# A change to a kernel

A Trainium2 kernel in raw Bass. Each change is traced through the code before it is run; then its result is given, and at the end why.

## The inputs

From the reference program:

~~~python
D_MODEL = 1024
BATCH = 1
SEQ = 1024
DEPTH = 2
CTX_LEN = 256
GRID_W = 64
ROPE_BASE = 10000.0
Q_BLOCK = 128
RMS_EPS = 1e-6
LN_EPS = 1e-5
A_WIDTH = 512
A_KERNEL = 31
B_HEADS = 4
B_HEAD_DIM = 64
B_V_DIM = 2 * B_HEAD_DIM
B_QK_COLS = B_HEADS * 2 * B_HEAD_DIM
B_WIDTH = B_HEADS * B_V_DIM
AB_IN = 2 * A_WIDTH + 2 * B_QK_COLS + B_WIDTH
AB_OUT = A_WIDTH + B_WIDTH
C_HEADS = 16
C_NOPE = 64
C_ROPE = 32
C_V = 64
C_Q_RANK = 768
C_KV_RANK = 256
C_IN = C_Q_RANK + C_KV_RANK + C_ROPE
FFN_HIDDEN = 2816
FFN_KERNEL = 3
N_EVEN = (DEPTH + 1) // 2
N_ODD = DEPTH // 2
kernel_name = 'hybrid_conv_diffattn_mla_dit_trunk'
_drawn_inputs = setup_inputs
def setup_inputs(seed: int = 0) -> dict:
    key = jax.random.key(seed)
    ks = iter(jax.random.split(key, 40))
    def nrm(shape, scale):
        return jax.random.normal(next(ks), shape, jnp.float32) * scale
    def gain(shape):
        return 1.0 + nrm(shape, 0.05)
    D = D_MODEL
    F = FFN_HIDDEN
    return {
        'x': nrm((BATCH, SEQ, D), 1.0),
        'c': nrm((BATCH, D), 1.0),
        'ctx': nrm((BATCH, CTX_LEN, D), 1.0),
        'c_ctx': nrm((D,), 1.0),
        'ada_w': nrm((DEPTH, D, 6 * D), 0.5 * D ** -0.5),
        'ada_b': nrm((DEPTH, 6 * D), 0.02),
        'norm_mix_pre': gain((DEPTH, D)),
        'norm_mix_post': gain((DEPTH, D)),
        'norm_ffn_pre': gain((DEPTH, D)),
        'norm_ffn_post': gain((DEPTH, D)),
        'ffn_w_up': nrm((DEPTH, D, 2 * F), D ** -0.5),
        'ffn_conv_w': nrm((DEPTH, FFN_KERNEL, F), FFN_KERNEL ** -0.5),
        'ffn_conv_b': nrm((DEPTH, F), 0.02),
        'ffn_w_down': nrm((DEPTH, F, D), F ** -0.5),
        'ab_w_in': nrm((N_EVEN, D, AB_IN), D ** -0.5),
        'a_conv_w': nrm((N_EVEN, A_KERNEL, A_WIDTH), A_KERNEL ** -0.5),
        'a_conv_b': nrm((N_EVEN, A_WIDTH), 0.02),
        'a_ln_g': gain((N_EVEN, A_WIDTH)),
        'a_ln_b': nrm((N_EVEN, A_WIDTH), 0.02),
        'b_lambda': nrm((N_EVEN, 4, B_HEAD_DIM), 0.1),
        'b_subln': gain((N_EVEN, B_V_DIM)),
        'ab_w_out': nrm((N_EVEN, AB_OUT, D), AB_OUT ** -0.5),
        'c_w_in': nrm((N_ODD, D, C_IN), D ** -0.5),
        'c_q_norm': gain((N_ODD, C_Q_RANK)),
        'c_kv_norm': gain((N_ODD, C_KV_RANK)),
        'c_w_uq': nrm((N_ODD, C_Q_RANK, C_HEADS * (C_NOPE + C_ROPE)), C_Q_RANK ** -0.5),
        'c_w_ukv': nrm((N_ODD, C_KV_RANK, C_HEADS * (C_NOPE + C_V)), C_KV_RANK ** -0.5),
        'c_w_out': nrm((N_ODD, C_HEADS * C_V, D), (C_HEADS * C_V) ** -0.5),
    }
def setup_inputs(seed=0):
    import zlib
    import numpy as np
    out = dict(_drawn_inputs(seed))
    spreads = {}
    factors = {'norm_mix_pre': 3.671,
     'norm_ffn_post': 2.856,
     'ffn_conv_b': 7.992,
     'a_conv_b': 7.653,
     'a_ln_g': 5.226,
     'a_ln_b': 8.0,
     'b_lambda': 7.274,
     'b_subln': 3.791,
     'c_q_norm': 8.0,
     'c_kv_norm': 3.805}
    for name, (base, spread) in spreads.items():
        noise = np.random.default_rng([zlib.crc32(name.encode()), seed]).standard_normal(out[name].shape)
        drawn = base * np.exp(spread * noise) if base else spread * noise
        out[name] = jnp.asarray(drawn.astype(out[name].dtype))
    for name, factor in factors.items():
        out[name] = (out[name] * factor).astype(out[name].dtype)
    return out
~~~

## The kernel

This version passes the check below. Parts that the changes do not touch are left out, as marked.

~~~python
import math
from collections import namedtuple
from contextlib import ExitStack, contextmanager
import numpy as np
import concourse.bass as bass
from concourse import mybir
F32 = mybir.dt.float32
F32R = mybir.dt.float32r
ALU = mybir.AluOpType
ACT = mybir.ActivationFunctionType
AX = mybir.AxisListType
P = 128
BANK = 512
# ... lines 14 to 16 left out
SEQ = 1024
CTX = 256
T = SEQ + CTX
XT = SEQ // P
# ... lines 21 to 30 left out
C_HEADS = 16
C_NOPE = 64
C_ROPE = 32
C_V = 64
# ... lines 35 to 43 left out
    def __init__(self, sem, ahead=0, step=1):
        self.sem, self.ahead, self.step = sem, ahead, step
# ... lines 46 to 59 left out
def exact_product(pe, out, a_hi, a_lo, b_hi, b_lo, first, last):
    pe.matmul(out, a_hi, b_hi, start=first, stop=False)
    pe.matmul(out, a_hi, b_lo, start=False, stop=False)
    return pe.matmul(out, a_lo, b_hi, start=False, stop=last)
# ... lines 64 to 72 left out
        def sb(label, shape):
            return ctx.enter_context(nc.sbuf_tensor(f"{name}_{label}", shape, F32))
        self.s, self.silu, self.mod, self.ada_w, self.ada_b = s, silu, mod, ada_w, ada_b
        self.first, self.groups, self.width, self.ks, self.ring = first, groups, width, ks, ring
# ... lines 77 to 79 left out
        self.bias = sb("ada_b", [P, 2, width])
        self.rows = sb("mod_rows", [P, 2, width])
# ... lines 82 to 90 left out
        g, part = divmod(n, self.pieces)
# ... lines 92 to 94 left out
        src = self.ada_w[layer].rearrange("(k p) n -> p k n", p=P)
# ... lines 96 to 106 left out
    def product(self, pe, n):
        s = self.s
        g, part = divmod(n, self.pieces)
        pe.wait_ge(self.ada_in[n % self.ring].sem, 16 * (n // self.ring + 1))
        if part == 0 and g:
            pe.wait_ge(s.row_done.sem, g)
        for k in range(self.ks):
            row_block = part * self.ks + k
            for j in range(self.TILES):
                mm = pe.matmul(self.ps(g)[j * BLOCK:(j + 1) * BLOCK, :], self.silu[:, row_block, :],
                               self.w[:, n % self.ring, k, j * self.width:(j + 1) * self.width],
                               start=row_block == 0, stop=row_block == KD - 1)
        mm.then_inc(s.ada_read.sem, 1)
# ... lines 120 to 183 left out
        def sb(label, shape, dt=F32):
            return ctx.enter_context(nc.sbuf_tensor(f"{name}_{label}", shape, dt))
        self.s, self.post, self.pre, self.kinds, self.ident = s, post, pre, kinds, ident
        self.turns = turns
# ... lines 188 to 193 left out
        self.rows = sb("rows", [P, kinds * (3 if post and pre else 1 if post else 2), D])
# ... lines 195 to 369 left out
    chunks = token_chunks(T)
# ... lines 371 to 381 left out
        def sb(label, shape, dt=F32):
            return ctx.enter_context(nc.sbuf_tensor(f"ab_{label}", shape, dt))
# ... lines 384 to 395 left out
        part = sb("part", [P, SEQ])
# ... lines 397 to 458 left out
            def rounded(i, j):
                act.wait_ge(s.sum_done.sem, 2 * i + j + 1)
                act.activation(qk_hi[:, j, :], qk_t[:, j, :], ACT.Copy).then_inc(s.qk_hi_done.sem, 1)
# ... lines 462 to 542 left out
            def rest(i, j):
                dve.wait_ge(s.qk_hi_done.sem, 2 * i + j + 1)
                dve.tensor_tensor(qk_t[:, j, :].bitcast(F32R), qk_t[:, j, :], qk_hi[:, j, :].bitcast(F32), ALU.subtract)\
                   .then_inc(s.qk_lo_done.sem, 1)
# ... lines 547 to 643 left out
            def turned(i, j):
                n = i * 2 + j
                pe.wait_ge(s.copied.sem, n + 1)
                if n:
                    pe.wait_ge(s.sin_part.sem, n)
                for c in range(2):
                    mm = pe.matmul(turn_ps[:, c, :], turn[:, :], qk_t[:, j, c * BANK:(c + 1) * BANK],
                                   start=True, stop=True)
                mm.then_inc(s.turned.sem, 1)
# ... lines 653 to 680 left out
        self.w, self.hi, self.lo = w, hi, lo
        self.width = w.shape[1]
# ... lines 683 to 698 left out
def ffn(nc, name, tokens, h_hi, h_lo, y_sum, w_up, conv_w, conv_b, w_down, residual=None, following=None):
    chunks = token_chunks(tokens)
# ... lines 701 to 710 left out
        def sb(label, shape, dt=F32):
            return ctx.enter_context(nc.sbuf_tensor(f"{name}_{label}", shape, dt))
# ... lines 713 to 907 left out
            def product(kind, bank, full, used, tile, piece):
                pe.wait_ge(s.w_ready, piece + 1)
                for c, (a, n) in enumerate(chunks):
                    if not (isinstance(tile, int) and tile == 0):
                        pe.wait_ge(used, (tile - 1) * NC + (c + 1))
                    for k in range(KD):
                        w = slice(k * P, (k + 1) * P)
                        mm = exact_product(pe, bank[:, c, 0:n], w_hi[:, kind, w], w_lo[:, kind, w],
                                           h_hi[:, k, a:a + n], h_lo[:, k, a:a + n],
                                           k == 0, k == KD - 1)
                    mm.then_inc(full, 1)
# ... lines 919 to 941 left out
        self.turned, self.product = [], []
# ... lines 943 to 952 left out
        self.turns = n - len(self.product)
def diff_attention(nc, o_heads, qk, v_rows, lam_vecs, ident, silu, mod, ada_w, ada_b, ada_first):
    KT = T // P
    UNITS = [(u, 0) for u in range(XT)] + [(u, XT) for u in range(XT, TT)]
    NU = len(UNITS)
    ALL = B_HEADS * NU
    PAIRS = NU // QP
    chunks = token_chunks(T)
# ... lines 961 to 963 left out
        first = unit(n)[1]
# ... lines 965 to 974 left out
    turn_fills, product_fill, ada_fill, released = [], [], [], []
# ... lines 976 to 988 left out
    with ExitStack() as ctx:
        def sb(label, shape, dt=F32):
            return ctx.enter_context(nc.sbuf_tensor(f"da_{label}", shape, dt))
        q_st = sb("q_stacked", [P, 2, 2, T], F32R)
        k_hi = sb("k_hi", [P, 2, 2, T], F32R)
        k_lo = sb("k_lo", [P, 2, 2, T], F32R)
# ... lines 995 to 997 left out
        pt = sb("pt", [P, 2, KT + 1, QP * P])
        o_t = sb("o", [P, 2, QP * P])
# ... lines 1000 to 1003 left out
        s_ps = ctx.enter_context(nc.psum_tensor("da_scores", [P, 2, 3 * BANK], F32))
        t_ps = ctx.enter_context(nc.psum_tensor("da_turned", [P, 2, BANK], F32))
# ... lines 1006 to 1009 left out
        qk_in, v_in = [s.qk0_in, s.qk1_in], [s.v0_in, s.v1_in]
# ... lines 1011 to 1014 left out
        NEG_MAX, SUMS, INVERSE, FACTOR = 0, 2, 4, 6
# ... lines 1016 to 1071 left out
            def turn_copy(n):
                pair, cols = n // QP, slice(n % QP * P, (n % QP + 1) * P)
                if n % QP == 0 and pair >= 2:
                    act.wait_ge(s.o_out.sem, pair - 1)
                for f, group in zip(turn_fills[n], groups(n)):
                    act.wait_ge(s.t_full.sem, released[f][1])
                    last = group[-1] + (2 if group[-1] == KT - 1 else 1)
                    act.activation(pt[:, pair % 2, group[0]:last, cols],
                                   t_ps[:, f % 2, 0:(last - group[0]) * P].rearrange("p (k n) -> p k n", n=P),
                                   ACT.Copy).then_inc(s.t_copied.sem, 1)
# ... lines 1082 to 1119 left out
            def output(pair):
                dve.wait_ge(s.o_full.sem, pair + 1)
                if pair >= 2:
                    dve.wait_ge(o_stored[pair % 2].sem, 16 * (pair // 2))
                dve.tensor_tensor(o_t[:, pair % 2, :], t_ps[:, product_fill[pair] % 2, 0:QP * P], pt[:, pair % 2, KT, :], ALU.mult)\
                   .then_inc(s.o_out.sem, 1)
# ... lines 1126 to 1169 left out
            def turned(n, at):
                f, group = turn_fills[n][at], groups(n)[at]
                if at == 0:
                    pe.wait_ge(s.p_done.sem, n + 1)
                free(f)
                for g, kt in enumerate(group):
                    mm = pe.transpose(t_ps[:, f % 2, g * P:(g + 1) * P], e1[:, n % 3, kt * P:(kt + 1) * P],
                                      ident[:, :])
                if group[-1] == KT - 1:
                    g = len(group)
                    mm = pe.transpose(t_ps[:, f % 2, g * P:(g + 1) * P],
                                      stats[:, n % 4, INVERSE:INVERSE + 1].broadcast_to([P, P]), ident[:, :])
                mm.then_inc(s.t_full.sem, 1)
            def product(pair):
                h, first, f = pair // PAIRS, unit(pair * QP)[1], product_fill[pair]
                if pair % PAIRS == 0:
                    pe.wait_ge(v_in[h % 2].sem, 16 * (h // 2 + 1))
                free(f)
                pe.wait_ge(s.t_copied.sem, copies_before[pair * QP + QP - 1])
                for kt in range(first, KT):
                    mm = pe.matmul(t_ps[:, f % 2, 0:QP * P], v[:, h % 2, kt, :], pt[:, pair % 2, kt, :],
                                   start=kt == first, stop=kt == KT - 1)
                mm.then_inc(s.o_full.sem, 1)
# ... lines 1193 to 1209 left out
    def __init__(self, nc, ctx, name, w_out, raw=None):
        self.w_out = w_out
        self.hi = ctx.enter_context(nc.sbuf_tensor(f"{name}_w_hi", [P, KD, D], F32R))
        self.lo = ctx.enter_context(nc.sbuf_tensor(f"{name}_w_lo", [P, KD, D], F32R))
# ... lines 1214 to 1226 left out
def join_project(nc, y_hi, y_lo, conv_out, o_heads, ln_g, ln_b, subln, w_out, post, pre, x_old, x_new, ident):
    AT = A_WIDTH // P
# ... lines 1229 to 1231 left out
    X, H, F, JUNK = 2, 5, 6, 7
# ... lines 1233 to 1238 left out
    with ExitStack() as ctx:
        def sb(label, shape, dt=F32):
            return ctx.enter_context(nc.sbuf_tensor(f"out0_{label}", shape, dt))
        work = sb("work", [P, 8, D])
        w_hi, w_lo = (sb(f"w_{n}", [P, KD, D], F32R) for n in ("hi", "lo"))
# ... lines 1244 to 1252 left out
        ones = sb("ones", [P, P])
        minus_half = sb("minus_half", [P, NORMS])
        ps = ctx.enter_context(nc.psum_tensor("out0_ps", [P, 2, D], F32))
        turned_ps = ctx.enter_context(nc.psum_tensor("out0_turned", [P, 2, BANK], F32))
# ... lines 1257 to 1266 left out
        w_in = [s.w0_in, s.w1_in, s.w2_in, s.w3_in, s.w4_in, s.w5_in, s.w6_in, s.w7_in]
# ... lines 1268 to 1345 left out
            def spread(t):
                if t >= N:
                    return
                pe.wait_ge(s.rstd_done.sem, t + 1)
                pe.transpose(line_ps, rstd[:, t, B_HEADS:NORMS].broadcast_to([P, P]), ident[:, :])
                for j in range(B_HEADS):
                    mm = pe.transpose(head_ps[:, j * P:(j + 1) * P], rstd[:, t, j:j + 1].broadcast_to([P, P]), ident[:, :])
                mm.then_inc(s.spread.sem, 1)
# ... lines 1354 to 1541 left out
            def rest(t):
                dve.wait_ge(s.h_hi.sem, t + 1)
                dve.tensor_tensor(y_lo[:, :, tokens(t)], work[:, F, :].rearrange("p (k n) -> p k n", n=P),
                                  y_hi[:, :, tokens(t)].bitcast(F32), ALU.subtract).then_inc(s.h_lo.sem, 1)
# ... lines 1546 to 1598 left out
def project_out(nc, name, y_hi, y_lo, tokens, weights, post, pre, x_old, x_new, ident, split_here=False):
    N = tokens // P
    with ExitStack() as ctx:
        w_hi, w_lo = weights.hi, weights.lo
        y = weights.raw
        ps = ctx.enter_context(nc.psum_tensor(f"{name}_ps", [P, 2, D], F32))
# ... lines 1605 to 1660 left out
        def _(dve):
# ... lines 1662 to 1667 left out
            for t in range(N + 2):
# ... lines 1669 to 1672 left out
                if t >= 2:
                    rows = slice((t - 2) * P, (t - 1) * P)
# ... lines 1675 to 1683 left out
def project_latents(nc, y_sum, post, pre, x_old, x_new, w_hi, w_lo, q_gain, kv_gain, cq, ckv, k_pe, ident):
# ... lines 1685 to 1687 left out
    LT = LATENTS // P
    QT = C_Q_RANK // P
    groups = ((0, 4), (4, LT), (LT, LT + 1))
# ... lines 1691 to 1698 left out
    with ExitStack() as ctx:
        def sb(label, shape, dt=F32):
            return ctx.enter_context(nc.sbuf_tensor(f"lat_{label}", shape, dt))
# ... lines 1702 to 1717 left out
        turned = ctx.enter_context(nc.psum_tensor("lat_turned", [P, 2, BANK], F32))
        ps = ctx.enter_context(nc.psum_tensor("lat_ps", [P, 3, BANK], F32))
# ... lines 1720 to 1778 left out
        def _(pe):
# ... lines 1780 to 1786 left out
            def product(t):
                pe.wait_ge(s.h_lo.sem, t + 1)
                if t:
                    pe.wait_ge(s.p_copied.sem, t)
                for b, (a, n) in enumerate(splits):
                    for k in range(KD):
                        mm = exact_product(pe, ps[:, b, 0:n], h_hi[:, t % 2, k, :], h_lo[:, t % 2, k, :],
                                           w_hi[:, k, a:a + n], w_lo[:, k, a:a + n], k == 0, k == KD - 1)
                mm.then_inc(s.p_full.sem, 1)
# ... lines 1796 to 1813 left out
        def _(act):
# ... lines 1815 to 1826 left out
            def modulated(t):
# ... lines 1828 to 1832 left out
                for k in range(KD):
                    ins = act.activation(h[:, k, :], turned[:, k // 4, k % 4 * P:(k % 4 + 1) * P], ACT.Identity,
# ... lines 1835 to 1840 left out
            def copy(t):
# ... lines 1842 to 1844 left out
                for b, (a, n) in enumerate(splits):
                    ins = act.activation(p_t[:, t % 2, a:a + n], ps[:, b, 0:n], ACT.Copy)
                ins.then_inc(s.p_copied.sem, 1)
            def square_latents(t):
                act.wait_ge(s.p_copied.sem, t + 1)
                act.wait_ge(s.pre_squared.sem, min(t + 4, N))
                for j, (a, b) in enumerate(((0, C_Q_RANK), (C_Q_RANK, LATENTS))):
                    if t or j:
                        act.wait_ge(s.p_squared.sem, 2 * t + j)
                    act.activation(junk[:, a:b], p_t[:, t % 2, a:b], ACT.Square,
                                   accum_out=norms[:, j, t:t + 1]).then_inc(s.p_squared.sem, 1)
# ... lines 1856 to 1878 left out
        def _(dve):
# ... lines 1880 to 1906 left out
            def rest(t):
                dve.wait_ge(s.h_hi.sem, t + 1)
                dve.tensor_tensor(h_lo[:, t % 2, :, :], h[:, :, :], h_hi[:, t % 2, :, :].bitcast(F32), ALU.subtract)\
                   .then_inc(s.h_lo.sem, 1)
            def norm_latents(t):
                for j, (a, b) in enumerate(((0, C_Q_RANK), (C_Q_RANK, LATENTS))):
                    dve.wait_ge(s.p_rstd.sem, 2 * t + j + 1)
                    part = p_t[:, t % 2, a:b]
# ... lines 1915 to 1954 left out
FIRST_LOADS = 8
def load_head(sp, h, q, k, q_parts, k_parts, signal):
    for dst, src in ((k[0], k_parts[0]), (q[0], q_parts[0]), (q[1], q_parts[1]), (k[1], k_parts[1])):
        sp.dma_start(dst[0:C_NOPE, :].bitcast(F32), src[h * C_NOPE:(h + 1) * C_NOPE, :]).then_inc(signal, 16)
    first = C_HEADS * C_NOPE + h * C_ROPE
    for dst, src in zip(q, q_parts):
        sp.dma_start(dst[C_NOPE:C_NOPE + C_ROPE, :].bitcast(F32), src[first:first + C_ROPE, :]).then_inc(signal, 16)
def load_positions(sp, k, k_parts, signal):
    for dst, src in zip(k, k_parts):
        sp.dma_start(dst[C_NOPE:C_NOPE + C_ROPE, :].bitcast(F32),
                     src[C_HEADS * C_NOPE:C_HEADS * C_NOPE + C_ROPE, :]).then_inc(signal, 16)
def project_heads(nc, q_parts, k_parts, v_rows, cq, ckv, k_pe, w_uq, w_ukv, cos, sin, turn, q_first, k_first, first_in):
    CK, KK = C_Q_RANK // P, C_KV_RANK // P
    HD = C_NOPE + C_ROPE
# ... lines 1969 to 1983 left out
        return sum(has_rest[m] for m in range(n % 2, n, 2))
    at_pe = [n for n, (kind, _) in enumerate(items) if kind == "pe"]
    with ExitStack() as ctx:
        def sb(label, shape, dt=F32):
            return ctx.enter_context(nc.sbuf_tensor(f"up_{label}", shape, dt))
        cq_hi, cq_lo = (sb(f"cq_{n}", [P, CK, SEQ], F32R) for n in ("hi", "lo"))
        ckv_hi, ckv_lo = (sb(f"ckv_{n}", [P, KK, T], F32R) for n in ("hi", "lo"))
        wkv_hi, wkv_lo = (sb(f"wkv_{n}", [P, KK, 2, C_HEADS * C_V], F32R) for n in ("hi", "lo"))
        wq_hi, wq_lo = (sb(f"wq_{n}", [P, WSLOTS, CK, P], F32R) for n in ("hi", "lo"))
# ... lines 1993 to 1998 left out
        out_hi, out_lo = (sb(f"out_{n}", [P, 2, T], F32R) for n in ("hi", "lo"))
        main_ps = ctx.enter_context(nc.psum_tensor("up_main", [P, 2, 3 * BANK], F32))
# ... lines 2001 to 2005 left out
        x_in, w_in = (s.x0_in, s.x1_in), (s.w0_in, s.w1_in)
        hi_stored, lo_stored = (s.hi0_stored, s.hi1_stored), (s.lo0_stored, s.lo1_stored)
        block = ctx.enter_context(nc.Block())
        def x_half(x, m, slot=None):
# ... lines 2010 to 2028 left out
        def _(sp):
            def latents(m):
                if m >= 2:
                    sp.wait_ge(s.x_split.sem, m - 1)
                src = ckv[m * P:(m + 1) * P, :] if m < KK else cq[(m - KK) * P:(m - KK + 1) * P, :]
                sp.dma_start(x_half(x_raw, m, m % 2), src).then_inc(x_in[m % 2].sem, 16)
            def weights(m):
                if m >= 2:
                    sp.wait_ge(s.w_split.sem, m - 1)
                if m < GROUPS:
                    sp.dma_start(w_raw[:, m % 2, 0:KK * KV_W].rearrange("p (k n) -> p k n", k=KK),
                                 w_ukv.rearrange("(k p) n -> p k n", p=P)[:, :, m * KV_W:(m + 1) * KV_W])\
                      .then_inc(w_in[m % 2].sem, 16)
                else:
                    g = m - GROUPS
                    sp.dma_start(w_raw[:, m % 2, :].rearrange("p (k n) -> p k n", k=CK),
                                 w_uq.rearrange("(k p) n -> p k n", p=P)[:, :, g * Q_W:(g + 1) * Q_W])\
                      .then_inc(w_in[m % 2].sem, 16)
# ... lines 2047 to 2049 left out
            sp.dma_start(pe_t[:, :], k_pe).then_inc(s.pe_in.sem, 16)
# ... lines 2051 to 2068 left out
        def _(pe):
            def turned(g):
                pe.wait_ge(s.q_copied.sem, g + 1)
                if g:
                    pe.wait_ge(s.q_step.sem, 2 * g)
                for a, n in q_chunks:
                    mm = pe.matmul(turn_ps[:, a:a + n], turn[:, :], q_t[:, g % 2, a:a + n], start=True, stop=True)
                mm.then_inc(s.q_turned.sem, 1)
# ... lines 2077 to 2086 left out
            for n, (kind, j) in enumerate(items):
# ... lines 2088 to 2099 left out
                elif kind == "kpe":
                    pe.wait_ge(s.pe_in.sem, 16)
# ... lines 2102 to 2104 left out
                elif kind == "v":
                    pe.wait_ge(s.w_split.sem, GROUPS)
                    rows = slice(j * P, (j + 1) * P)
# ... lines 2108 to 2125 left out
        def _(act):
            def latents(m):
                act.wait_ge(x_in[m % 2].sem, 16 * (m // 2 + 1))
                act.activation(x_half((ckv_hi, cq_hi), m), x_half(x_raw, m, m % 2), ACT.Copy).then_inc(s.x_hi.sem, 1)
            def kv_weights(m):
                act.wait_ge(w_in[m % 2].sem, 16 * (m // 2 + 1))
                for k in range(KK):
                    ins = act.activation(kv_half(wkv_hi, m, k), kv_raw(m, k), ACT.Copy)
                ins.then_inc(s.w_hi.sem, 1)
            def q_weights(m):
                g = m // 3
                act.wait_ge(w_in[g % 2].sem, 16 * ((GROUPS + g) // 2 + 1))
                act.activation(q_half(wq_hi, m), q_raw(m), ACT.Copy).then_inc(s.tile_hi.sem, 1)
# ... lines 2139 to 2143 left out
            def rounded(n, src, width, rows=P, scale=1.0):
                room(n)
                act.activation(out_hi[0:rows, n % 2, 0:width], src, ACT.Copy, scale=scale).then_inc(s.hi_done.sem, 1)
# ... lines 2147 to 2150 left out
            for n, (kind, j) in enumerate(items):
                src = main_ps[:, n % 2, :]
# ... lines 2153 to 2184 left out
        def _(dve):
            def latents(m):
                dve.wait_ge(s.x_hi.sem, m + 1)
                dve.tensor_tensor(x_half((ckv_lo, cq_lo), m), x_half(x_raw, m, m % 2),
                                  x_half((ckv_hi, cq_hi), m).bitcast(F32), ALU.subtract).then_inc(s.x_split.sem, 1)
            def kv_weights(m):
                dve.wait_ge(s.w_hi.sem, m + 1)
                for k in range(KK):
                    ins = dve.tensor_tensor(kv_half(wkv_lo, m, k), kv_raw(m, k), kv_half(wkv_hi, m, k).bitcast(F32),
                                            ALU.subtract)
                ins.then_inc(s.w_split.sem, 1)
# ... lines 2196 to 2210 left out
            for n, (kind, j) in enumerate(items):
                src = main_ps[:, n % 2, :]
                out = out_lo[:, n % 2, :]
                hi = out_hi[:, n % 2, :].bitcast(F32)
# ... lines 2215 to 2239 left out
                else:
                    m = tile_of(kind, j)
                    if m % 3 == 1:
                        g = m // 3
                        turned = q_t[:, g % 2, 0:SEQ]
# ... lines 2245 to 2247 left out
                        dve.tensor_tensor(turned, turned, cos_t[:, :], ALU.mult).then_inc(s.q_step.sem, 1)
                        dve.wait_ge(s.q_step.sem, 2 * g + 2)
                        dve.tensor_tensor(turned, turned, sin_part[:, :], ALU.add).then_inc(s.q_sum.sem, 1)
# ... lines 2251 to 2262 left out
        def _(pool):
            for n, (kind, j) in enumerate(items):
                hi, lo = (x[:, n % 2, :].bitcast(F32) for x in (out_hi, out_lo))
                pool.wait_ge(s.hi_done.sem, n + 1)
                if kind == "v":
                    pool.dma_start(v_rows[j * P:(j + 1) * P, :], hi[:, 0:C_HEADS * C_V])\
                        .then_inc(hi_stored[n % 2].sem, 16)
                    continue
                if kind in ("k", "kpe"):
                    dst, width = k_parts, T
                    first, rows = (j * P, P) if kind == "k" else (C_HEADS * C_NOPE, C_ROPE)
                else:
                    dst, width, rows = q_parts, SEQ, P
                    first = j * P if kind == "nope" else C_HEADS * C_NOPE + j * P
                pool.dma_start(dst[0][first:first + rows, :], hi[0:rows, 0:width]).then_inc(hi_stored[n % 2].sem, 16)
                pool.wait_ge(s.lo_done.sem, rests(n))
                pool.dma_start(dst[1][first:first + rows, :], lo[0:rows, 0:width]).then_inc(lo_stored[n % 2].sem, 16)
            for m in range(2):
                pool.wait_ge(hi_stored[m].sem, 16 * len(range(m, N, 2)))
                pool.wait_ge(lo_stored[m].sem, 16 * sum(has_rest[m::2]))
# ... lines 2283 to 2340 stand in the diff
            load_positions(sp, ks[1], k_parts, s.pe_in.sem)
            head(1)
            values(1)
            for h in range(2, C_HEADS):
                head(h)
                values(h)
                if h == 4:
                    for k in range(KD):
                        sp.dma_start(w_raw[:, k, :], w_out[k * P:(k + 1) * P, :]).then_inc(s.w_in.sem, 16)
# ... lines 2350 to 2534 stand in the diff
          "c_kv_norm", "c_w_uq", "c_w_ukv", "c_w_out"]
def trunk(nc, i, consts, ropes, out):
    def scratch(label, *shape):
        return nc.dram_tensor(f"scratch_{label}", list(shape), F32, kind="Internal").ap()
    mod = scratch("mod", 2, 2 * 6 * D)
    conv_out = scratch("conv", A_WIDTH, T)
    qk = [scratch(f"qk_{part}", 4 * B_HEADS * B_DIM, T) for part in ("hi", "lo")]
    v_rows = scratch("v", T, A_WIDTH)
    def mods(layer, part, kinds=2):
        first = (layer * 6 + part) * D
        return [mod[r, first:first + D] for r in range(kinds)]
    x = i.x[0]
    ctx_rows = i.ctx[0]
    with ExitStack() as ctx:
        def sb(label, shape, dt=F32):
            return ctx.enter_context(nc.sbuf_tensor(label, shape, dt))
        ident, turn_a, turn_c = (sb(n, [P, P]) for n in ("ident", "turn_a", "turn_c"))
# ... lines 2552 to 2567 left out
            return lambda t: rows[t * P:(t + 1) * P, :]
        with ExitStack() as layer0:
            y_hi = layer0.enter_context(nc.sbuf_tensor("y_hi0", [P, KD, T], F32R))
            y_lo = layer0.enter_context(nc.sbuf_tensor("y_lo0", [P, KD, T], F32R))
            join_project(nc, y_hi, y_lo, conv_out, o_heads, i.a_ln_g[0], i.a_ln_b[0], i.b_subln[0], i.ab_w_out[0],
                         (mods(0, MIX_GATE), i.norm_mix_post[0]),
                         (mods(0, FFN_SCALE), mods(0, FFN_SHIFT), i.norm_ffn_pre[0]), old_rows, tile_of(x1), ident)
            with nc.sbuf_tensor("y_sum0", [P, TT, D], F32, side="right") as y_sum:
                ffn(nc, "ffn0", T, y_hi, y_lo, y_sum, i.ffn_w_up[0], i.ffn_conv_w[0], i.ffn_conv_b[0],
                    i.ffn_w_down[0], following=NextWeights(i.c_w_in[0], y_hi, y_lo))
                cq, ckv, k_pe = scratch("cq", C_Q_RANK, SEQ), scratch("ckv", C_KV_RANK, T), scratch("k_pe", C_ROPE, T)
                project_latents(nc, y_sum, (mods(0, FFN_GATE), i.norm_ffn_post[0]),
                                (mods(1, MIX_SCALE), mods(1, MIX_SHIFT), i.norm_mix_pre[1]), tile_of(x1),
                                tile_of(x2), y_hi, y_lo, i.c_q_norm[0], i.c_kv_norm[0], cq, ckv, k_pe, ident)
        q_parts = [scratch(f"mla_q_{part}", C_HEADS * (C_NOPE + C_ROPE), SEQ) for part in ("hi", "lo")]
        k_parts = [scratch(f"mla_k_{part}", C_HEADS * C_NOPE + C_ROPE, T) for part in ("hi", "lo")]
# ... lines 2584 to 2590 stand in the diff
            project_heads(nc, q_parts, k_parts, mla_v, cq, ckv, k_pe, i.c_w_uq[0], i.c_w_ukv[0], ropes[2], ropes[3],
                          turn_c, q_first, k_first, first_in)
            y_hi = layer1.enter_context(nc.sbuf_tensor("y_hi1", [P, KD, SEQ], F32R))
            y_lo = layer1.enter_context(nc.sbuf_tensor("y_lo1", [P, KD, SEQ], F32R))
            with ExitStack() as projection:
                w_raw = projection.enter_context(nc.sbuf_tensor("out1_raw", [P, KD, D], F32))
                latent_attention(nc, y_hi, y_lo, q_parts, k_parts, mla_v, ident, w_raw, i.c_w_out[0], q_first,
                                 k_first, first_in)
                first_head.close()
                weights = OutWeights(nc, projection, "out1", i.c_w_out[0], w_raw)
                project_out(nc, "out1", y_hi, y_lo, SEQ, weights, (mods(1, MIX_GATE, 1), i.norm_mix_post[1]),
                            (mods(1, FFN_SCALE, 1), mods(1, FFN_SHIFT, 1), i.norm_ffn_pre[1]), tile_of(x2),
                            tile_of(x3), ident, split_here=True)
            with nc.sbuf_tensor("y_sum1", [P, XT, D], F32, side="right") as y_sum:
                ffn(nc, "ffn1", SEQ, y_hi, y_lo, y_sum, i.ffn_w_up[1], i.ffn_conv_w[1], i.ffn_conv_b[1],
                    i.ffn_w_down[1], ((mods(1, FFN_GATE, 1), i.norm_ffn_post[1]), tile_of(x3), tile_of(out)))
# ... lines 2607 to 2610 left out
        half = dims // 4
# ... lines 2612 to 2637 left out
~~~

## The check

Each version is built for the chip and then run in the instruction-level simulator with its race detector on. The run must end, and the outputs must be finite and agree with the reference within bounds. A version can fail by a data race, a semaphore race, a deadlock, NaN or inf, wrong values, a read of memory that it has not written, or a refusal by the build. The simulator fills memory that was never written with NaN and refuses most reads of bytes that still belong to an earlier tile.

## Change 1, to the kernel above

~~~diff
--- before.py
+++ after.py
@@ -2283,58 +2283,53 @@
 def latent_attention(nc, y_hi, y_lo, q_parts, k_parts, v_rows, ident, w_raw, w_out, q_first, k_first, first_in):
     HD = C_NOPE + C_ROPE
     KT = TT
-    UNITS = C_HEADS * XT
-    PAIRS = UNITS // 2
-    PER_HEAD = XT // 2
+    UNITS = 4
+    Q = UNITS * P
+    JOBS = C_HEADS * SEQ // Q
+    HEAD_JOBS = SEQ // Q
+    SUMMED = C_V + 1
+    LAG = 2
+    SLOTS = 4
+    ROUGH = (0, 2, 4, 6)
+    TURN = 5
+    SHIFT = 8
     chunks = token_chunks(T)
-    groups = (range(0, 4), range(4, 8), range(8, KT))
-    FILLS = 7
-    PRODUCT = 2
-    E_SLOTS = 3
-    def fill(unit, group):
-        return unit // 2 * FILLS + ((0, 1, 3), (4, 5, 6))[unit % 2][group]
-    def product_fill(pair):
-        return (pair + 1) * FILLS + (PRODUCT if pair + 1 < PAIRS else 0)
-    def fills(f):
-        return f + 1 - (1 if f >= PRODUCT else 0)
-    by_vector = ((0, 0), (1, 1))
-    def copies(unit, group):
-        order = [(u, g) for u in range(2) for g in range(3)]
-        upto = order[:order.index((unit % 2, group)) + 1]
-        vector = sum(x in by_vector for x in upto)
-        return unit // 2 * 2 + vector, unit // 2 * 4 + len(upto) - vector
+    def turns(job):
+        return job // HEAD_JOBS % 2 == 1
+    def turns_upto(job):
+        return sum(turns(j) for j in range(job + 1))
     with ExitStack() as ctx:
         def sb(label, shape, dt=F32):
             return ctx.enter_context(nc.sbuf_tensor(f"mla_{label}", shape, dt))
-        qs = q_first, [sb(f"q_{n}", [HD, SEQ], F32R) for n in ("hi", "lo")]
-        ks = k_first, [sb(f"k_{n}", [HD, T], F32R) for n in ("hi", "lo")]
-        v = sb("v", [P, 2, KT, C_V])
-        e = sb("e", [P, E_SLOTS, T])
-        pt = sb("pt", [P, 2, 2, KT, P])
-        inv_rows = sb("inv_rows", [P, 2, P])
-        inv_t = sb("inv_t", [P, 2, P])
-        o_t = sb("o", [P, 2, 2, P])
-        neg_max = sb("neg_max", [P, UNITS])
-        sums = sb("sums", [P, UNITS])
-        inv = sb("inv", [P, UNITS])
-        s_ps = ctx.enter_context(nc.psum_tensor("mla_scores", [P, 2, 3 * BANK], F32))
-        t_ps = ctx.enter_context(nc.psum_tensor("mla_turned", [P, 2, BANK], F32))
+        qs = q_first, [sb(f"q_{n}", [HD + 1, SEQ], F32R) for n in ("hi", "lo")]
+        ks = k_first, [sb(f"k_{n}", [HD + 1, T], F32R) for n in ("hi", "lo")]
+        v = sb("v", [P, 2, KT, SUMMED])
+        pt = sb("pt", [P, SLOTS, Q])
+        neg_max = sb("neg_max", [P, 2, UNITS, HD + 1])
+        inv = sb("inv", [P, 2, UNITS])
+        o_t = sb("o", [P, HEAD_JOBS, UNITS, 2 * C_V])
+        rough_ps = ctx.enter_context(nc.psum_tensor("mla_rough", [P, 3 * BANK], F32))
+        s_ps = ctx.enter_context(nc.psum_tensor("mla_scores", [P, 2, Q], F32))
+        o_ps = ctx.enter_context(nc.psum_tensor("mla_products", [P, 2, BANK], F32))
+        t_ps = ctx.enter_context(nc.psum_tensor("mla_turned", [P, Q], F32))
         s = ctx.enter_context(stage(nc, "mla", [
-            "pe_in", "qk0_in", "qk1_in", "v0_in", "v1_in", "w_in", "s_full", "max", "exp", "inverted", "inv_spread", "t_full",
-            "copied_vector", "copied_scalar", "o_done", "y_rounded", "y_done"], inherited=[first_in]))
+            "pe_in", "qk0_in", "qk1_in", "v0_in", "v1_in", "w_in", "zeroed", "ones", "rough_full", "max", "shift_full",
+            "shifted", "s_full", "exp", "p_done", "inverted", "o_read", "y_full", "y_rounded", "y_done"],
+            inherited=[first_in]))
         qk_in, v_in = (s.qk0_in, s.qk1_in), (s.v0_in, s.v1_in)
         QK_LOADS = 6
+        ONES = 4
         block = ctx.enter_context(nc.Block())
         @block.sync
         def _(sp):
             def head(h):
                 if h >= 2:
-                    sp.wait_ge(s.s_full.sem, (h - 1) * XT)
+                    sp.wait_ge(s.s_full.sem, (h - 1) * HEAD_JOBS * KT)
                 load_head(sp, h, qs[h % 2], ks[h % 2], q_parts, k_parts, qk_in[h % 2].sem)
             def values(h):
                 if h >= 2:
-                    sp.wait_ge(s.o_done.sem, (h - 1) * PER_HEAD)
-                sp.dma_start(v[:, h % 2, :, :],
+                    sp.wait_ge(s.p_done.sem, (h - 1) * HEAD_JOBS * KT)
+                sp.dma_start(v[:, h % 2, :, 0:C_V],
                              v_rows.rearrange("(t p) n -> p t n", p=P)[:, :, h * C_V:(h + 1) * C_V])\
                   .then_inc(v_in[h % 2].sem, 16)
             values(0)
@@ -2350,185 +2345,166 @@
             sp.wait_ge(s.w_in.sem, 16 * KD)
         @block.tensor
         def _(pe):
-            def scores(n, c):
-                h, t = divmod(n, XT)
-                if n >= UNITS:
+            def queries(job):
+                h, half = divmod(job, HEAD_JOBS)
+                return h, half * Q, qs[h % 2], ks[h % 2]
+            def rough(job, u):
+                if job >= JOBS:
                     return
-                if c == 0:
-                    if n == 0:
-                        pe.wait_ge(first_in, 16 * FIRST_LOADS)
-                    elif t == 0:
-                        pe.wait_ge(qk_in[h % 2].sem, 16 * QK_LOADS * ((h + 1) // 2))
-                        if h == 1:
-                            pe.wait_ge(s.pe_in.sem, 32)
-                    if n >= 2:
-                        pe.wait_ge(s.exp.sem, n - 1)
-                a, width = chunks[c]
-                tokens = slice(t * P, (t + 1) * P)
-                (q_hi, q_lo), (k_hi, k_lo) = qs[h % 2], ks[h % 2]
-                mm = exact_product(pe, s_ps[:, n % 2, a:a + width], q_hi[:, tokens], q_lo[:, tokens],
-                                   k_hi[:, a:a + width], k_lo[:, a:a + width], True, True)
-                if c == len(chunks) - 1:
-                    mm.then_inc(s.s_full.sem, 1)
-            def bank_free(f):
-                pair, at = divmod(f - 2, FILLS)
-                if f < 2:
+                h, first, (q_hi, _), (k_hi, _) = queries(job)
+                if u == 0 and job == 0:
+                    pe.wait_ge(first_in, 16 * FIRST_LOADS)
+                elif u == 0 and job % HEAD_JOBS == 0:
+                    pe.wait_ge(qk_in[h % 2].sem, 16 * QK_LOADS * ((h + 1) // 2))
+                    if h == 1:
+                        pe.wait_ge(s.pe_in.sem, 32)
+                if job * UNITS + u:
+                    pe.wait_ge(s.max.sem, job * UNITS + u)
+                for a, width in chunks:
+                    mm = pe.matmul(rough_ps[:, a:a + width], q_hi[0:HD, first + u * P:first + (u + 1) * P],
+                                   k_hi[0:HD, a:a + width], start=True, stop=True)
+                mm.then_inc(s.rough_full.sem, 1)
+            def shift(job):
+                if job >= JOBS:
                     return
-                if at == PRODUCT and pair == 0:
-                    at = 0
-                if at == PRODUCT:
-                    pe.wait_ge(s.o_done.sem, pair)
-                    return
-                unit, group = ((0, 0), (0, 1), None, (0, 2), (1, 0), (1, 1), (1, 2))[at]
-                vector, scalar = copies(pair * 2 + unit, group)
-                if (unit, group) in by_vector:
-                    pe.wait_ge(s.copied_vector.sem, vector)
-                else:
-                    pe.wait_ge(s.copied_scalar.sem, scalar)
-            def turned(n, g):
-                f = fill(n, g)
-                if g == 0:
-                    pe.wait_ge(s.exp.sem, n + 1)
-                bank_free(f)
-                for m, kt in enumerate(groups[g]):
-                    mm = pe.transpose(t_ps[:, f % 2, m * P:(m + 1) * P], e[:, n % E_SLOTS, kt * P:(kt + 1) * P],
-                                      ident[:, :])
-                if n % 2 and g == 2:
-                    pe.wait_ge(s.inv_spread.sem, n // 2 + 1)
-                    mm = pe.transpose(t_ps[:, f % 2, 2 * P:3 * P], inv_rows[:, n // 2 % 2, :], ident[:, :])
-                mm.then_inc(s.t_full.sem, 1)
-            def product(pair):
-                f = product_fill(pair)
-                h = pair // PER_HEAD
-                bank_free(f)
-                vector, scalar = copies(2 * pair + 1, 2)
-                pe.wait_ge(s.copied_vector.sem, vector)
-                pe.wait_ge(s.copied_scalar.sem, scalar)
-                if pair % PER_HEAD == 0:
-                    pe.wait_ge(v_in[h % 2].sem, 16 * (h // 2 + 1))
+                pe.wait_ge(s.max.sem, (job + 1) * UNITS)
+                if job == 0:
+                    pe.wait_ge(s.ones.sem, ONES)
+                if job >= 2 and turns_upto(job - 2):
+                    pe.wait_ge(s.y_done.sem, turns_upto(job - 2))
+                for u in range(UNITS):
+                    mm = pe.transpose(t_ps[0:HD + 1, u * P:(u + 1) * P], neg_max[:, job % 2, u, :], ident[:, :])
+                mm.then_inc(s.shift_full.sem, 1)
+            def scores(job, kt):
+                h, first, (q_hi, q_lo), (k_hi, k_lo) = queries(job)
+                n = job * KT + kt
+                if kt == 0:
+                    pe.wait_ge(s.shifted.sem, job + 1)
+                if n >= 2:
+                    pe.wait_ge(s.exp.sem, n - 1)
+                out, keys, tokens = s_ps[:, n % 2, :], slice(kt * P, (kt + 1) * P), slice(first, first + Q)
+                pe.matmul(out, k_hi[0:HD + 1, keys], q_hi[0:HD + 1, tokens], start=True, stop=False)
+                pe.matmul(out, k_hi[0:HD, keys], q_lo[0:HD, tokens], start=False, stop=False)
+                pe.matmul(out, k_lo[0:HD, keys], q_hi[0:HD, tokens], start=False, stop=True).then_inc(s.s_full.sem, 1)
+            def product(n):
+                job, kt = divmod(n, KT)
+                h = job // HEAD_JOBS
+                pe.wait_ge(s.exp.sem, n + 1)
+                if kt == 0:
+                    if job >= 2:
+                        pe.wait_ge(s.o_read.sem, job - 1)
+                    if job % HEAD_JOBS == 0:
+                        pe.wait_ge(v_in[h % 2].sem, 16 * (h // 2 + 1))
+                for u in range(UNITS):
+                    mm = pe.matmul(o_ps[:, job % 2, u * SUMMED:(u + 1) * SUMMED],
+                                   pt[:, n % SLOTS, u * P:(u + 1) * P], v[:, h % 2, kt, :],
+                                   start=kt == 0 and u == 0,
+                                   stop=kt == KT - 1 and u == UNITS - 1)
+                mm.then_inc(s.p_done.sem, 1)
+            def turned(job):
+                pe.wait_ge(s.o_read.sem, job + 1)
+                if job + 1 < JOBS:
+                    pe.wait_ge(s.shifted.sem, job + 2)
+                for u in range(UNITS):
+                    mm = pe.transpose(t_ps[:, u * P:(u + 1) * P], o_t[:, job % HEAD_JOBS, u, :], ident[:, :])
+                mm.then_inc(s.y_full.sem, 1)
+            for u in range(UNITS):
+                rough(0, u)
+            shift(0)
+            for job in range(JOBS):
                 for kt in range(KT):
-                    for half in range(2):
-                        mm = pe.matmul(t_ps[half * C_V:(half + 1) * C_V, f % 2, 0:P], v[:, h % 2, kt, :],
-                                       pt[:, pair % 2, half, kt, :], start=kt == 0, stop=kt == KT - 1)
-                mm.then_inc(s.t_full.sem, 1)
-            for n in range(2):
-                for c in range(len(chunks)):
-                    scores(n, c)
-            for p in range(PAIRS):
-                a, b = 2 * p, 2 * p + 1
-                scores(a + 2, 0)
-                turned(a, 0)
-                scores(a + 2, 1)
-                turned(a, 1)
-                scores(a + 2, 2)
-                if p:
-                    product(p - 1)
-                turned(a, 2)
-                scores(b + 2, 0)
-                turned(b, 0)
-                scores(b + 2, 1)
-                turned(b, 1)
-                scores(b + 2, 2)
-                turned(b, 2)
-            product(PAIRS - 1)
-        def copy_room(eng, n):
-            if n >= 4:
-                eng.wait_ge(s.t_full.sem, fills(product_fill(n // 2 - 2)))
+                    n = job * KT + kt
+                    scores(job, kt)
+                    if kt == SHIFT:
+                        shift(job + 1)
+                    if n >= LAG:
+                        product(n - LAG)
+                    if kt in ROUGH:
+                        rough(job + 1, ROUGH.index(kt))
+                    if kt == TURN and job and turns(job - 1):
+                        turned(job - 1)
+            for n in range(JOBS * KT - LAG, JOBS * KT):
+                product(n)
+            turned(JOBS - 1)
         @block.scalar
         def _(act):
-            def exponential(n):
-                if n >= UNITS:
+            def exponential(job, kt):
+                n = job * KT + kt
+                act.wait_ge(s.s_full.sem, n + 1)
+                if n >= SLOTS:
+                    act.wait_ge(s.p_done.sem, n - SLOTS + 1)
+                act.activation(pt[:, n % SLOTS, :], s_ps[:, n % 2, :], ACT.Exp).then_inc(s.exp.sem, 1)
+            def shift_copy(job):
+                if job >= JOBS:
                     return
-                act.wait_ge(s.max.sem, n + 1)
-                if n >= E_SLOTS:
-                    act.wait_ge(s.t_full.sem, fills(fill(n - E_SLOTS, 2)))
-                act.activation(e[:, n % E_SLOTS, :], s_ps[:, n % 2, 0:T], ACT.Exp, bias=neg_max[:, n:n + 1],
-                               accum_out=sums[:, n:n + 1]).then_inc(s.exp.sem, 1)
-            def turn_copy(n, g):
-                f = fill(n, g)
-                act.wait_ge(s.t_full.sem, fills(f))
-                copy_room(act, n)
-                group = groups[g]
-                ins = act.activation(pt[:, n // 2 % 2, n % 2, group[0]:group[-1] + 1, :],
-                                     t_ps[:, f % 2, 0:len(group) * P].rearrange("p (k n) -> p k n", n=P), ACT.Copy)
-                if n % 2 and g == 2:
-                    ins = act.activation(inv_t[:, n // 2 % 2, :], t_ps[:, f % 2, 2 * P:3 * P], ACT.Copy)
-                ins.then_inc(s.copied_scalar.sem, 1)
-            exponential(0)
-            for p in range(PAIRS):
-                a, b = 2 * p, 2 * p + 1
-                exponential(a + 1)
-                turn_copy(a, 1)
-                exponential(b + 1)
-                turn_copy(a, 2)
-                turn_copy(b, 0)
-                turn_copy(b, 2)
+                h, half = divmod(job, HEAD_JOBS)
+                act.wait_ge(s.shift_full.sem, job + 1)
+                act.activation(qs[h % 2][0][HD:HD + 1, half * Q:(half + 1) * Q], t_ps[HD:HD + 1, :], ACT.Copy)\
+                   .then_inc(s.shifted.sem, 1)
+            def rounded(job):
+                h, half = divmod(job, HEAD_JOBS)
+                act.wait_ge(s.y_full.sem, turns_upto(job))
+                act.activation(y_hi[:, h // 2, half * Q:(half + 1) * Q], t_ps[:, :], ACT.Copy)\
+                   .then_inc(s.y_rounded.sem, 1)
+            shift_copy(0)
+            for job in range(JOBS):
+                for kt in range(KT):
+                    exponential(job, kt)
+                    if kt == TURN and job and turns(job - 1):
+                        rounded(job - 1)
+                    if kt == SHIFT:
+                        shift_copy(job + 1)
+            rounded(JOBS - 1)
         @block.vector
         def _(dve):
-            def maximum(n):
-                if n >= UNITS:
+            def maximum(job, u):
+                if job >= JOBS:
                     return
-                dve.wait_ge(s.s_full.sem, n + 1)
-                dve.tensor_reduce(neg_max[:, n:n + 1], s_ps[:, n % 2, 0:T], AX.X, ALU.max, negate=True)\
+                dve.wait_ge(s.rough_full.sem, job * UNITS + u + 1)
+                if job >= 2:
+                    dve.wait_ge(s.shift_full.sem, job - 1)
+                dve.tensor_reduce(neg_max[:, job % 2, u, HD:HD + 1], rough_ps[:, 0:T], AX.X, ALU.max, negate=True)\
                    .then_inc(s.max.sem, 1)
-            def turn_copy(n, g):
-                f = fill(n, g)
-                dve.wait_ge(s.t_full.sem, fills(f))
-                copy_room(dve, n)
-                group = groups[g]
-                dve.tensor_copy(pt[:, n // 2 % 2, n % 2, group[0]:group[-1] + 1, :],
-                                t_ps[:, f % 2, 0:len(group) * P].rearrange("p (k n) -> p k n", n=P))\
-                   .then_inc(s.copied_vector.sem, 1)
-            def inverse(p):
-                dve.wait_ge(s.exp.sem, 2 * p + 2)
-                dve.reciprocal(inv[:, 2 * p:2 * p + 2], sums[:, 2 * p:2 * p + 2]).then_inc(s.inverted.sem, 1)
-            def output(p):
-                f = product_fill(p)
-                dve.wait_ge(s.t_full.sem, fills(f))
-                if p >= 2:
-                    dve.wait_ge(s.y_done.sem, p - 1)
-                rows = slice(p // PER_HEAD % 2 * C_V, (p // PER_HEAD % 2 + 1) * C_V)
-                for half in range(2):
-                    at = slice(half * C_V, (half + 1) * C_V)
-                    ins = dve.tensor_tensor(o_t[rows, p % 2, half, :], t_ps[at, f % 2, 0:P], inv_t[at, p % 2, :],
-                                            ALU.mult)
-                ins.then_inc(s.o_done.sem, 1)
-            maximum(0)
-            maximum(1)
-            for p in range(PAIRS):
-                a, b = 2 * p, 2 * p + 1
-                turn_copy(a, 0)
-                maximum(a + 2)
-                inverse(p)
-                if p:
-                    output(p - 1)
-                turn_copy(b, 1)
-                maximum(b + 2)
-            output(PAIRS - 1)
+            def output(job):
+                h, half = divmod(job, HEAD_JOBS)
+                dve.wait_ge(s.p_done.sem, (job + 1) * KT)
+                out = o_ps[:, job % 2, 0:UNITS * SUMMED].rearrange("p (u c) -> p u c", c=SUMMED)
+                dve.reciprocal(inv[:, job % 2, :].rearrange("p (u a) -> p u a", a=1), out[:, :, C_V:SUMMED])\
+                   .then_inc(s.inverted.sem, 1)
+                if turns_upto(job - 1) and h >= 2:
+                    dve.wait_ge(s.y_full.sem, h // 2 * HEAD_JOBS - HEAD_JOBS + half + 1)
+                dve.wait_ge(s.inverted.sem, job + 1)
+                dve.tensor_tensor(o_t[:, half, :, h % 2 * C_V:(h % 2 + 1) * C_V], out[:, :, 0:C_V],
+                                  inv[:, job % 2, :].rearrange("p (u a) -> p u a", a=1)
+                                  .broadcast_to([P, UNITS, C_V]), ALU.mult).then_inc(s.o_read.sem, 1)
+            def rest(job):
+                h, half = divmod(job, HEAD_JOBS)
+                hi, lo = (y[:, h // 2, half * Q:(half + 1) * Q] for y in (y_hi, y_lo))
+                dve.wait_ge(s.y_rounded.sem, turns_upto(job))
+                dve.tensor_tensor(lo, t_ps[:, :], hi.bitcast(F32), ALU.subtract).then_inc(s.y_done.sem, 1)
+            dve.memset(neg_max[:, 0, :, :], 0.0).then_inc(s.zeroed.sem, 1)
+            dve.memset(neg_max[:, 1, :, :], 0.0).then_inc(s.zeroed.sem, 1)
+            dve.wait_ge(s.zeroed.sem, 2)
+            for u in range(UNITS):
+                maximum(0, u)
+            for job in range(JOBS):
+                maximum(job + 1, 0)
+                if job:
+                    output(job - 1)
+                maximum(job + 1, 1)
+                maximum(job + 1, 2)
+                if job and turns(job - 1):
+                    rest(job - 1)
+                maximum(job + 1, 3)
+            output(JOBS - 1)
+            rest(JOBS - 1)
         @block.gpsimd
         def _(pool):
-            def spread(p):
-                pool.wait_ge(s.inverted.sem, p + 1)
-                if p >= 2:
-                    pool.wait_ge(s.t_full.sem, fills(fill(2 * p - 3, 2)))
-                pool.tensor_copy(inv_rows[:, p % 2, :].rearrange("p (a b) -> p a b", b=C_V),
-                                 inv[:, 2 * p:2 * p + 2].rearrange("p (a b) -> p a b", b=1)
-                                 .broadcast_to([P, 2, C_V])).then_inc(s.inv_spread.sem, 1)
-            spread(0)
-            for p in range(PAIRS):
-                if p + 1 < PAIRS:
-                    if p:
-                        pool.wait_ge(s.y_done.sem, p)
-                    spread(p + 1)
-                    pool.wait_ge(s.inv_spread.sem, p + 2)
-                h, j = divmod(p, PER_HEAD)
-                rows = slice(h % 2 * C_V, (h % 2 + 1) * C_V)
-                hi, lo = (y[rows, h // 2, j * 2 * P:(j + 1) * 2 * P] for y in (y_hi, y_lo))
-                src = o_t[rows, p % 2, :, :].rearrange("p t q -> p (t q)")
-                pool.wait_ge(s.o_done.sem, p + 1)
-                pool.tensor_copy(hi, src).then_inc(s.y_rounded.sem, 1)
-                pool.wait_ge(s.y_rounded.sem, p + 1)
-                pool.tensor_tensor(lo, src, hi.bitcast(F32), ALU.subtract).then_inc(s.y_done.sem, 1)
+            cells = [k_hi[HD:HD + 1, :].bitcast(F32) for k_hi, _ in ks] + [v[:, n, :, C_V:SUMMED] for n in range(2)]
+            for n, ones in enumerate(cells):
+                if n:
+                    pool.wait_ge(s.ones.sem, n)
+                pool.memset(ones, 1.0).then_inc(s.ones.sem, 1)
 INPUTS = ["x", "c", "ctx", "c_ctx", "ada_w", "ada_b", "norm_mix_pre", "norm_mix_post", "norm_ffn_pre",
           "norm_ffn_post", "ffn_w_up", "ffn_conv_w", "ffn_conv_b", "ffn_w_down", "ab_w_in", "a_conv_w",
           "a_conv_b", "a_ln_g", "a_ln_b", "b_lambda", "b_subln", "ab_w_out", "c_w_in", "c_q_norm",
@@ -2584,7 +2560,7 @@
         mla_v = scratch("mla_v", T, C_HEADS * C_V)
         with ExitStack() as layer1:
             first_head = ExitStack()
-            q_first, k_first = ([first_head.enter_context(nc.sbuf_tensor(f"{name}_first_{part}", [C_NOPE + C_ROPE, n],
+            q_first, k_first = ([first_head.enter_context(nc.sbuf_tensor(f"{name}_first_{part}", [C_NOPE + C_ROPE + 1, n],
                                                                      F32R, side="right")) for part in ("hi", "lo")]
                                 for name, n in (("q", SEQ), ("k", T)))
             first_in = nc.alloc_semaphore(name="first_in")
~~~

### Trace

1. The diff in order.
   - Constants: UNITS=4, Q=512, JOBS=32, HEAD_JOBS=2, SUMMED=65, LAG=2, SLOTS=4.
   - SBUF: `qs`/`ks` have 97 rows; `v` gains a ones column; `pt`, `neg_max`, `inv` and `o_t` are reshaped; `e`, `inv_rows`, `inv_t` and `sums` go.
   - PSUM: `rough_ps`, `s_ps`, `o_ps`, `t_ps`. The semaphore list is new.
   - Sync: the waits before the q/k and `v` loads count `s_full` and `p_done`.
   - Tensor, scalar and vector programs are rewritten; gpsimd only writes ones.
   - `trunk`: `q_first`/`k_first` get 97 rows.

2. Space. `rough_ps` is 3 banks, `s_ps` 2, `o_ps` 2, `t_ps` 1: 8 of 8, and the removed set was also 6+2. `o_ps` uses 4*65=260 of 512 columns. In SBUF, `pt` falls from 20480 to 8192 bytes, `e` (15360) goes, `neg_max` is 3104 and `o_t` 4096. More rows cost no bytes per partition. The total shrinks.

3. Who writes row 96? For keys, `pool.memset(ones, 1.0)` writes `k_hi[HD:HD+1]` of both slots, then `v[:, n, :, 64:65]`: four increments. PE waits `s.ones` at 4 in `shift(0)`, ahead of every `scores` and `product`. `load_head` writes rows 0:64 and 64:96, and the `v` load writes 0:C_V, so the ones survive reloads. For queries, `shift_copy` writes row 96 of `q_hi` from `t_ps[96]`. The lo products use `[0:HD]`, so row 96 of `q_lo` and `k_lo` is never read. `neg_max` columns 0:96 are zeroed and DVE waits `zeroed` at 2 before any maximum. No unwritten read.

4. Operands. The partition starts are 0 or 96. `shift_copy` reads partition 96 and writes partition 96. DVE `tensor_tensor` in `output` and `rest` has one PSUM input and one SBUF input. Gpsimd touches SBUF only. Transposing [128,97] gives `t_ps[0:97, 128 columns]`. Every matmul stays in one bank, with at most 512 columns. The F32 view used for the ones is the one `load_head` uses for its DMA writes, and 1.0 has no bits to round away. Legal on the printed lines.

5. Does `start=kt == 0 and u == 0` corrupt `o_ps`? The Trainium skill's PSUM page says `first_mm` clears the bits of the whole bank in the written quadrants, and a matmul without it overwrites where bits are clear. At kt=0, u=0 clears bank job%2 on 128 partitions; u=1..3 write columns 65:130, 130:195 and 195:260, find clear bits and overwrite; kt=1..9 accumulate. The other job has its own bank. The page also says the stop flag has no effect on hardware. The sums are right.

6. `s_ps` and `pt`. For n=0,1 no wait; n=2 waits `exp`>=1, which frees slot 0; n=319 waits 318. `exponential` at n=4 waits `p_done`>=1, and n=319 waits 316, freeing slot 3. `product(n-2)` waits `exp`>=n-1. ACT at n needs `product(n-4)`, which PE issues during iteration n-2. No cycle, and PE and ACT stay in different banks.

7. `rough_ps` and `neg_max`. `rough(job,u)` waits `max`>=4*job+u, so the prior reduction has read the three banks. `maximum(job,u)` waits `rough_full`>=4*job+u+1. From job 2 it waits `shift_full`>=job-1, meaning the transpose of job-2 has read that slot. `shift(job)` waits `max`>=4*(job+1).

8. `t_ps` has three users. In loop j, `turned(j-1)` comes at kt 5 and `shift(j+1)` at kt 8. `turned(j-1)` waits `shifted`>=j+1, so the row of shift(j) was copied. `shift(j+1)` waits `y_done`>=turns_upto(j-1). For j=3: turns_upto(2)=1, the increment of rest(2). For j=4: 2. `rest` waits `y_rounded`, so ACT and DVE do not share the bank at once.

9. The tail: `shift(32)` returns without waiting, so can `turned(31)` overwrite `t_ps` while `rest(30)` reads it? `turned(31)` waits `o_read`>=32. DVE issues output(30), rest(30), then output(31), which alone brings `o_read` to 32. The Trainium skill states that the VectorE queue is strict FIFO and the next op does not start until the pipe empties; moreover output(31) itself waits on its own reciprocal, issued after rest(30). rest(30) in turn waited `y_rounded`>=15, so ACT has read too. The overwrite is ordered.

10. `o_ps` and `o_t`. `product` kt=0 of job 2 waits `o_read`>=1; of job 31 it waits 30. `output(job)` waits `p_done`>=10*(job+1) and `inverted` before using `inv`. Overwriting `o_t`: job 4 (h=2, half 0) waits `y_full`>=1, which is turned(2); job 5 waits 2; job 31 (h=15, half 1) waits 7*2-2+2=14, the turn of head 13's second half. `turned(2)` waits `o_read`>=3, and both column halves of half 0 come from jobs 0 and 2.

11. Is there a cycle in loop j? DVE runs maximum u=0, output(j-1), u=1, u=2, rest(j-1), u=3. PE's rough at kt 0,2,4,6 waits for the preceding maximum. output(j-1) needs the product of job j-1, kt 9, issued at kt 1, before rough u=1's result is needed at kt 4. rest(j-1) needs turned at kt 5 and ACT's `rounded` after exp kt 5, whose input is already issued. Maximum u=3 needs rough at kt 6; shift at kt 8 needs that and `y_done`. ACT copies the shift after exp kt 8, and scores(j+1,0) waits it. Everything points backwards. At j=31 the maxima and rough calls return, and the rest drains.

12. Loads. `head(2)` waits `s_full`>=20, all of head 0; `head(15)` waits 280. Rough reads of those slots come earlier on PE. `values(2)` waits `p_done`>=20. `qk_in` thresholds: h=1 slot 1 at 96, h=2 slot 0 at 96, h=3 slot 1 at 192, matching head 0 being counted on `first_in`. `shift_copy` overwrites columns last read by job-4, whose `s_full` ACT already consumed.

13. Values. The shift is the maximum of q_hi·k_hi only. The omitted lo terms are a small relative part of the score, so the exponent stays close to or below zero. The rounded shift multiplies numerator and the ones-column sum alike and cancels. Could a sum be zero? The top key gives about 1. The transpose puts even heads in rows 0:64 and odd heads in 64:128 of `y_hi[:, h//2]`, as the removed code did.

14. Forecast. No step leaves a fault standing. The riskiest access is the last `turned(31)` write of `t_ps`, closed by `o_read`>=32 following rest(30) on DVE. A remaining doubt is how builder checks view the shared accumulation bank and one-row fp32r operands. A pass is expected.

Verdict before the run: it passes the check (chance of passing: 85 in 100).

### Result

The version passed the check.

## Why change 1 passed

A near version failed with a data race:

~~~text
RaceCondition: Serialization hazard (Pool instruction with Q7 core 0 writing SBUF partitions 96-111 then Pool instruction with Q7 core 6 writing SBUF partitions 96-111): the earlier instruction is Pool instruction #287 and engine Pool is only synchronized with Pool instructions through #285 when the current instruction issues; two Q7 cores both reading, or both writing, the same 16 SBUF partitions at the same time can corrupt data and hang the Pool engine (seen on trn2 hardware). Make the Pool engine wait for the earlier instruction's completion before it issues the current one.
Earlier instruction:
[cut]
~~~

From that version to this one:

~~~diff
--- before.py
+++ after.py
@@ -2399,5 +2399,6 @@
                     mm = pe.matmul(o_ps[:, job % 2, u * SUMMED:(u + 1) * SUMMED],
                                    pt[:, n % SLOTS, u * P:(u + 1) * P], v[:, h % 2, kt, :],
-                                   start=kt == 0, stop=kt == KT - 1)
+                                   start=kt == 0 and u == 0,
+                                   stop=kt == KT - 1 and u == UNITS - 1)
                 mm.then_inc(s.p_done.sem, 1)
             def turned(job):
@@ -2500,8 +2501,9 @@
         @block.gpsimd
         def _(pool):
-            for k_hi, _ in ks:
-                pool.memset(k_hi[HD:HD + 1, :].bitcast(F32), 1.0).then_inc(s.ones.sem, 1)
-            for slot in range(2):
-                pool.memset(v[:, slot, :, C_V:SUMMED], 1.0).then_inc(s.ones.sem, 1)
+            cells = [k_hi[HD:HD + 1, :].bitcast(F32) for k_hi, _ in ks] + [v[:, n, :, C_V:SUMMED] for n in range(2)]
+            for n, ones in enumerate(cells):
+                if n:
+                    pool.wait_ge(s.ones.sem, n)
+                pool.memset(ones, 1.0).then_inc(s.ones.sem, 1)
 INPUTS = ["x", "c", "ctx", "c_ctx", "ada_w", "ada_b", "norm_mix_pre", "norm_mix_post", "norm_ffn_pre",
           "norm_ffn_post", "ffn_w_up", "ffn_conv_w", "ffn_conv_b", "ffn_w_down", "ab_w_in", "a_conv_w",
~~~

Pool's four ones-memsets could most easily have broken. The key-row writes start at partition 96, so Q7 core 0 serves partitions 96-111. The `v` writes start at partition 0, so core 6 serves those partitions. Consecutive Pool instructions do not order the cores against each other. `pool.wait_ge(s.ones.sem, n)` makes each memset wait for the previous one's completion.

The near version issues all four with no wait. Its message names a core 0 write and then a core 6 write on 96-111, with Pool synchronized only through #285 while #287 is open. The pair is likely the second `k_hi` memset and the first `v` memset. The bytes differ; the message forbids two cores writing the same 16 partitions at once. That rule comes from the message. The GPSIMD page supplies only the missing ordering between cores.

The accumulation flags are the second risk. With `start=kt == 0` for every `u`, each later start clears the bank's bits (PSUM page), so at kt=1 the slices u=0, 1 and 2 overwrite their kt=0 sums. That effect is not shown by the near run, which reports the race. `start=kt == 0 and u == 0` clears once, before the four disjoint slices are filled.

The trace in hindsight. The forecast was right. Step 5 closed the accumulation risk with the correct bank-wide clearing rule. The main gap is in step 3: it counts "four increments" and the PE wait at 4, but never tests the memsets against each other or cites `pool.wait_ge(s.ones.sem, n)`, the line whose absence made the near version fail. Step 9 leans on the Vector pipe-empty wording without the page's caveat that an op that is not held can start earlier; its second reason, the wait on the later reciprocal, does not depend on that wording. The pass settles step 14's doubts about the shared bank and the one-row operands for the build and simulator only; a chip run is not run.

To carry over. When several accumulation groups are open at once in one PSUM bank and quadrant, check that of their matmuls at most the first issued there has the start flag.
